# A change to a kernel

A Trainium2 kernel in raw Bass. Each change is traced through the code before it is run; then its result is given, and at the end why.

## The inputs

From the reference program:

~~~python
D_MODEL = 1024
BATCH = 1
SEQ = 256
DEPTH = 2
GRID_W = 64
CTX_LEN = 256
NORM_EPS = 1e-6
ROPE_BASE = 10000.0
NEG_INF = -1e30
A_HEADS = 8
A_KV_HEADS = 2
A_HEAD_DIM = 64
WINDOW = 128
A_BLOCK = 128
B_WIDTH = 512
B_GROUPS = 4
B_CHUNK = 128
C_HEADS = 8
C_Q_LORA = 384
C_KV_LORA = 256
C_NOPE = 64
C_ROPE = 32
C_V = 64
C_BLOCK = 128
D_WIDTH = 512
D_CONV = 3
N_EXPERTS = 16
EXPERT_FF = 1024
EC_FACTOR = 2
A_Q_W = A_HEADS * A_HEAD_DIM
A_KV_W = A_KV_HEADS * A_HEAD_DIM
EVEN_CTX_COLS = 2 * A_KV_W
EVEN_IN = EVEN_CTX_COLS + A_Q_W + 2 * B_WIDTH
EVEN_OUT = A_Q_W + B_WIDTH
ODD_CTX_COLS = C_KV_LORA + C_ROPE
ODD_IN = ODD_CTX_COLS + C_Q_LORA + 3 * D_WIDTH
ODD_OUT = C_HEADS * C_V + D_WIDTH
N_EVEN = (DEPTH + 1) // 2
N_ODD = DEPTH // 2
HEAD_DIM = 64
DIL_GROUPS = ((128, 1), (512, 4), (2048, 16))
HEADS_PER_DIL_GROUP = 4
N_HEADS_A = HEADS_PER_DIL_GROUP * len(DIL_GROUPS)
N_HEADS_B = 6
N_HEADS_C = 6
N_HEADS = N_HEADS_A + N_HEADS_B + N_HEADS_C
ROPE_THETA = 500000.0
def setup_inputs(seed=0):
    out = dict(first_inputs(seed))
    for name, value in second_inputs(seed + 1).items():
        if name != "x":
            out[name + "_2"] = value
    return out
def setup_inputs(seed=0):
    import zlib
    import numpy as np
    out = dict(_drawn_inputs(seed))
    spreads = {}
    factors = {'mod_b': 3.142,
     'norm2_g': 2.799,
     'ev_sink': 8.0,
     'ev_sgu_norm_g': 4.486,
     'od_q_norm_g': 8.0,
     'od_kv_norm_g': 8.0}
    for name, (base, spread) in spreads.items():
        noise = np.random.default_rng([zlib.crc32(name.encode()), seed]).standard_normal(out[name].shape)
        drawn = base * np.exp(spread * noise) if base else spread * noise
        out[name] = jnp.asarray(drawn.astype(out[name].dtype))
    for name, factor in factors.items():
        out[name] = (out[name] * factor).astype(out[name].dtype)
    return out
~~~

## The kernel

This version passes the check below. Parts that the changes do not touch are left out, as marked.

~~~python
from contextlib import ExitStack
import itertools
import numpy as np
import concourse.bass as bass
from concourse import mybir
F32 = mybir.dt.float32
F32R = mybir.dt.float32r
ALU = mybir.AluOpType
ACT = mybir.ActivationFunctionType
AX = mybir.AxisListType
P = 128
D = 1024
# ... lines 13 to 17 left out
CHUNK = 4096
SLOTS = 6
BANKS = 8
NCOL = CHUNK // KD
GRID_W = 64
N_EXP = 16
CAP = 2 * SEQ // N_EXP
PER_GROUP = P // CAP
GROUPS = N_EXP // PER_GROUP
# ... lines 27 to 45 left out
def steps_of(n, stages):
    last = max(lag for _, lag in stages)
    return [[(name, step - lag) for name, lag in stages if 0 <= step - lag < n] for step in range(n + last)]
# ... lines 49 to 102 left out
        for which, name, u in events:
# ... lines 104 to 113 left out
for at in (ATT_ACT, ATT_DVE):
# ... lines 115 to 117 left out
AB_AT = [sum(AB_EVENTS[:u]) for u in range(len(AB_UNITS))]
# ... lines 119 to 133 left out
def odz_schedule():
    before = None
    for c in ODZ_ORDER:
        for k in range(KD):
            yield "w", c, k
            if before is not None and k == 1:
                yield from (("z", before, t) for t in range(z_tiles("odz", before)))
        before = c
    yield "tail", None, None
    yield from (("z", before, t) for t in range(z_tiles("odz", before)))
# ... lines 144 to 153 left out
def moe_schedule():
    yield "gather", 0, None
    for g in range(GROUPS):
        for e in range(PER_GROUP):
# ... lines 158 to 165 left out
            yield "down", g, e
    yield "comb", GROUPS - 1, None
FF_ORDER = pipeline(N_FF, [("up", 0), ("down", 1)])
# ... lines 169 to 172 left out
def _tickets():
    turns = [0] * BANKS
    at = {ALL_BANKS: 0, GEMM_BANKS: 0, ATT_BANKS: 0, LAST_BANK: 0, MID_BANKS: 0}
# ... lines 176 to 183 left out
    for layer in range(2):
# ... lines 185 to 211 left out
        else:
            stage("n1x", 4, GEMM_BANKS)
            stage("n1c", 4, MID_BANKS)
            for c in ODZ_ORDER:
                for t, bank in enumerate(ODZ_BANKS[c]):
# ... lines 217 to 249 left out
    before = list(turns)
    at[ALL_BANKS] = 0
# ... lines 252 to 256 left out
        for which, name, u in ATT_EVENTS.get(piece, ()):
            stage(which, b2_tickets(which, name, u), ATT_BANKS)
    at[ALL_BANKS] = 4
# ... lines 260 to 264 left out
    for which, j in FF_ORDER:
        stage(which, [(j, m) for m in range(4)] if which == "up" else [(j, t, h) for t in range(TT) for h in range(2)])
    TURNS_PER_LAYER[:] = [now - then for now, then in zip(turns, before)]
# ... lines 268 to 270 left out
CHUNK_AT = {}
CHUNK_LAP = {}
SLOT_OF = []
SPARE_SLOTS = (4, 5)
# ... lines 275 to 278 left out
EXTRA = (("moe0", 6), ("moe1", 6), ("moe1", 7), ("moe1", 8))
RING_SLOTS = {"moe0": (3, 1, 4, 5, 0, 2), "odd": (2, 3, 1, 0), "moe1": (2, 3, 4, 5, 1, 0)}
B2_SLOTS = (1, 0, 2, 3)
def _chunks():
    def put(key, slot):
        CHUNK_AT[key] = len(SLOT_OF)
        SLOT_OF.append(slot)
    ring = {name: itertools.cycle(slots) for name, slots in RING_SLOTS.items()}
    for c in range(MOD_EARLY):
        put(("mod0", c), EARLY_SLOTS[c])
    for n in range(2):
        put(("evz", EVZ_ORDER[n]), EVZ_SLOTS[n])
    mods = [(f"mod{layer}", c) for layer, c in EV_MODS.values()]
    for n, key in enumerate(mods):
        put(key, MOD_SLOTS[n])
        if n == 5:
            put(("evz", EVZ_ORDER[2]), EVZ_SLOTS[0])
        elif n == 9:
            put(("evz", EVZ_ORDER[3]), EVZ_SLOTS[1])
        elif n == 15:
            put(("mix0", 0), MIX0_SLOTS[0])
    put(("mix0", 1), MIX0_SLOTS[1])
    in_ring = [("moe0", k) for k in range(6 * N_EXP)] + [("odz", c) for c in ODZ_ORDER] + [("ukv", 0)]
    for key in in_ring + [("mix1", c) for c in range(2)] + [("moe1", k) for k in range(6 * N_EXP)]:
        put(key, None if key in EXTRA else next(ring.get(key[0], ring["odd"])))
    first = len(SLOT_OF)
    lap = [("qkv", c) for c in QKV_ORDER] + [("merge", c) for c in range(8)] + [("wo", c) for c in range(3)] + FF_ORDER
    assert len(lap) % SLOTS == len(lap) % len(B2_SLOTS) == 0
    CHUNK_LAP["b2"] = len(lap) // SLOTS
    for layer in range(B2_LAYERS):
        for n, key in enumerate(lap):
            if layer == 0:
                CHUNK_AT[key] = len(SLOT_OF)
# ... lines 312 to 325 stand in the diff
Z_PIECES = [(name, c, k) for name, c in Z_CHUNKS for k in range(KD)]
Z_AT = {piece: n for n, piece in enumerate(Z_PIECES)}
Z_BUFS = {"evz": 3, "mix0": 3, "odz": 3, "mix1": 3}
EARLY_SPLIT = 2
Z_FIRST = {name: min(n for n, x in enumerate(Z_PIECES) if x[0] == name) for name in Z_BUFS}
Z_USED_UP_TO = [sum(k < KD - 1 for _, _, k in Z_PIECES[:n + 1]) for n in range(len(Z_PIECES))]
def early_split(name, c, k):
    return name != "mix0" and Z_AT[name, c, k] < Z_FIRST[name] + EARLY_SPLIT
def z_before(name, n):
    if name == "mix0" and n < Z_FIRST["mix0"] + Z_BUFS["mix0"]:
        return {0: Z_FIRST["mix0"] - 2, 1: Z_FIRST["mix0"] - 1}.get(n - Z_FIRST["mix0"])
    return n - Z_BUFS[name] if n - Z_BUFS[name] >= Z_FIRST[name] else None
LAST_TOGETHER = 3
def in_tail(name, c, k):
    return name in ("mix0", "mix1") and c == 1 and k >= KD - LAST_TOGETHER
def z_width(name, c):
    return {("evz", 3): 256, ("odz", 4): OD_TAIL}.get((name, c), 512)
PIECE = 1024
PIECES_PER_CHUNK = CHUNK // PIECE
PIECE_BUFS = 3
ATT_CHUNKS = [("qkv", c) for c in QKV_ORDER]
MLP_CHUNKS = [("merge", c) for c in range(8)] + [("wo", c) for c in range(3)] + FF_ORDER
BRANCHES = ((0, 2), (2, 5), (5, 8))
def fills_last(name, k, m):
    last = m == PIECES_PER_CHUNK - 1
    if name == "merge" and k % 4 == 3:
        return ("merge", (k // 4, "branch", 0 if m == 0 else 2, 1)) if m == 0 or last else None
    if name == "merge":
        return ("merge", (k // 4, "gate", k % 4, 1)) if last else None
    if name == "up":
        return ("up", (k, m))
    if name == "down":
        return ("down", (k, 1, 1)) if last else None
    return (name, (k, 1)) if last else None
PIECES = [(name, k, m) for name, k in ATT_CHUNKS + MLP_CHUNKS for m in range(PIECES_PER_CHUNK)]
PIECE_AT = {piece: n for n, piece in enumerate(PIECES)}
assert len(PIECES) % PIECE_BUFS == 0
USED_UP_TO = [sum(fills_last(*x) is None for x in PIECES[:n + 1]) for n in range(len(PIECES))]
def split_order(chunks):
    before = None
    for name, k in chunks:
        for m in range(PIECES_PER_CHUNK):
            yield "piece", name, k, m
            if m == 1 and before:
                yield "out", *before, None
            elif m == 2 and before:
                yield "late", *before, None
# ... lines 373 to 376 left out
            if (name, k, m) == ("up", 0, 0):
                yield "early", None, None, None
        before = (name, k)
    yield "out", *before, None
    yield "late", *before, None
# ... lines 382 to 421 left out
SMALL_W = ROUTER + 2 * KD * N_EXP + N_EXP
# ... lines 423 to 447 left out
B2_AH, B2_OH, B2_OL, B2_WH, B2_WL = 9216, 3072, 5120, 13312, 16384
FINAL_G = (5120, 1024)
NMIX_PARTS = (range(0, 2), range(2, 4), range(4, 8))
NMLP_EARLY = range(0, 6)
def program(nc, stream, base_c, small_c, ccols, x_in, modb, ev_pack, od_rope, od_pack, b2_masks, b2_rope, gains, out):
    with ExitStack() as ctx:
        def sb(name, shape):
            return ctx.enter_context(nc.sbuf_tensor(name, shape, F32))
        sems = {}
        def sem(name):
            if name not in sems:
                sems[name] = ctx.enter_context(nc.semaphore(name))
            return sems[name]
        ring = sb("ring", [P, SLOTS, CHUNK])
        ring_at = nc.sbuf_base - 4 * SLOTS * CHUNK
        X = sb("x", [P, 2 * TT, D])
        base = sb("base", [P, BASE_W])
        small = sb("small", [P, SMALL_W])
        sc = sb("silu_c", [P, KD, 32])
        modc = sb("mod_columns", [P, 2, 4, KD, 2])
        A1, B1, A2, B2 = ([modc[:, layer, n] for layer in range(2)] for n in range(4))
        stat = sb("statistics", [P, 584])
        arena_at = nc.sbuf_base
        arena = sb("arena", [P, ARENA])
        psum = [ctx.enter_context(nc.psum_tensor(f"bank{b}", [P, 512], F32)) for b in range(BANKS)]
        slot_loaded = [sem(f"slot_loaded{s}") for s in range(SLOTS)]
        slot_free = [sem(f"slot_free{s}") for s in range(SLOTS)]
        filled_sem = [sem(f"filled{b}") for b in range(BANKS)]
        drained_sem = [sem(f"drained{b}") for b in range(BANKS)]
        def region(off, *shape):
            n = int(np.prod(shape))
            v = arena[:, off:off + n]
            if len(shape) == 2:
                return v.rearrange("p (a b) -> p a b", a=shape[0])
            if len(shape) == 3:
                return v.rearrange("p (a b c) -> p a b c", a=shape[0], b=shape[1])
            return v
        def parts(name, off, *shape):
            return nc.alloc_sbuf_tensor_at(name, [P, *shape], F32R, offset=arena_at + 4 * off)
        ident = base[:, IDENT:IDENT + P]
        tri_le = base[:, TRI_LE:TRI_LE + P]
        tri_ge = base[:, TRI_GE:TRI_GE + P]
        ones = base[:, ONES:ONES + P]
        iota = base[:, IOTA:IOTA + CAP]
        def gain(off, n=KD):
            return small[:, off:off + n]
        def bank(name, key):
            return psum[BANK_OF[name, key]]
        def chunk(name, k):
            return ring[:, slot_of(CHUNK_AT[name, k]), :]
        def piece_of(name, k, m):
# ... lines 499 to 501 left out
            else:
                kts = 1 if name == "down" else 2
# ... lines 504 to 515 left out
            def vacant(self, name, key):
                if self.turn((name, key)):
                    self.eng.wait_ge(drained_sem[BANK_OF[name, key]], self.turn((name, key)))
# ... lines 519 to 585 left out
        spare_ring = ring[:, len(B2_SLOTS):SLOTS, :].rearrange("p a b -> p (a b)")
# ... lines 587 to 639 left out
        z_weights = {name: [[parts(f"{name}_{part}{n}", at, 512) for part, at in zip(("high", "low"), ats)] for n, ats in enumerate(places)]
                     for name, places in (("evz", EV_WEIGHTS), ("odz", OD_WEIGHTS), ("mix0", MIX_WEIGHTS), ("mix1", MIX1_WEIGHTS))}
        c1_hi, c1_lo = parts("mixed1_high", CAT1_HI, KD, SEQ), parts("mixed1_low", CAT1_LO, KD, SEQ)
        def extra_halves(n):
            return [region(at, CHUNK // 2) if at is not None else X[:, TT:2 * TT, :].rearrange("p a b -> p (a b)") for at in EXTRA_AT[n]]
        def moe_rows(moe, at, k, rows):
            if (moe, at) in EXTRA:
                half = extra_halves(EXTRA.index((moe, at)))[2 * k // rows]
                return half.rearrange("p (k n) -> p k n", k=rows // 2)[:, k % (rows // 2)]
            return chunk(moe, at).rearrange("p (k n) -> p k n", k=rows)[:, k]
        in_ring = ring_at + 4 * (SPARE_SLOTS[0] * CHUNK + SPARE_W)
        z_weights["evz"].append([nc.alloc_sbuf_tensor_at(f"evz_{part}2", [P, 512], F32R, offset=in_ring + 4 * 512 * n)
                                 for n, part in enumerate(("high", "low"))])
        in_ring = ring_at + 4 * (SPARE_SLOTS[0] * CHUNK + SPARE_ODW)
        z_weights["odz"].append([nc.alloc_sbuf_tensor_at(f"odz_{part}2", [P, 512], F32R, offset=in_ring + 4 * 512 * n)
                                 for n, part in enumerate(("high", "low"))])
        def z_piece(name, c, k):
            w = z_width(name, c)
            return chunk(name, c)[:, k * w:(k + 1) * w], *(v[:, 0:w] for v in z_weights[name][(Z_AT[name, c, k] - Z_FIRST[name]) % Z_BUFS[name]])
        mx, nm, ls, l, rl = (stat[:, 34 * n:34 * n + 34] for n in range(5))
        ss, rstd = stat[:, 170:178], stat[:, 178:186]
        bn, mv = stat[:, 186:210], stat[:, 210:218]
        lg, lge, lgs = stat[:, 218:282], stat[:, 282:346], stat[:, 346:354]
        pos = stat[:, 354:418]
        mkT = stat[:, 418:482]
        mx2 = stat[:, 482:522]
        ev_nsink = mx2[:, 0:8]
        layer_gain = stat[:, 522:538]
        ss2, rstd2 = stat[:, 538:544], stat[:, 544:550]
        root4, eps, final_col = stat[:, 550:554], stat[:, 554:555], stat[:, 555:563]
        mix_scale, mlp_scale = stat[:, 563:565], stat[:, 565:567]
        n_squares = [0]
        block = ctx.enter_context(nc.Block())
        @block.sync
        def _(sp):
            for dst, src, name in ((sc, ccols, "c_in"), (base, base_c, "base_in"), (small, small_c, "small_in"), (X, x_in, "x_in")):
                sp.dma_start(dst[:], src).then_inc(sem(name), 16)
            sp.wait_ge(sem("mod_clear"), 1)
            for q in range(4):
                sp.dma_start(mrow[32 * q:32 * q + 2, :], modb[0, q]).then_inc(sem("modb_in"), 16)
            for n in range(N_CHUNKS):
# ... lines 681 to 689 stand in the diff
        @block.gpsimd
        def _(pool):
            def load(dst, src, name):
                pool.dma_start(dst, src).then_inc(sem(name), 16)
            Banks(pool).filled("mod0", MOD_EARLY - 1)
            load(spare(SPARE_WIN, EV_WINDOWS), ev_pack[:, 0:EV_WINDOWS], "ev_in2")
            pool.wait_ge(sem("z_w_hi"), 1)
            load(region(EV_SGUW, EV_PACK_W - EV_WINDOWS), ev_pack[:, EV_WINDOWS:], "ev_in")
            pool.wait_ge(sem("mod_saved"), 1)
            Banks(pool).filled("modcol0", 1)
            for q in range(4):
                load(mrow[32 * q:32 * q + 2, :], modb[1, q], "modb_in2")
            def load_extra(n, half):
                at, size = CHUNK_AT[EXTRA[n]], CHUNK // 2
                load(extra_halves(n)[half], stream[at][:, half * size:(half + 1) * size], f"extra_in{n}")
            Banks(pool).drained("sgu", 3)
            load_extra(0, 0)
            pool.wait_ge(sem("z_used"), Z_USED_UP_TO[Z_AT["mix0", 1, 3]])
            load_extra(0, 1)
            x_done(pool, 0, 2 * TT - 1)
            load(region(OD_SHIFT, 4 * P + 3 * 512), od_pack, "od_in")
            load(region(OD_ROPE, 4 * 16), od_rope, "od_in2")
            Banks(pool).filled("odatt", ("o", len(OD_UNITS) - 1))
            for n in (2, 3):
                for half in range(2):
                    load_extra(n, half)
# ... lines 716 to 722 left out
            x_done(pool, 1, TT - 1)
            load(region(B2_MASK, 1792), b2_masks, "b2_in")
            load(region(B2_ROPE, 4 * 8), b2_rope, "b2_in2")
            pool.wait_ge(sem("b2_merged"), B2_LAYERS * 4)
            load(final_g[1], gains[1], "fg_in")
        @block.tensor
        def _(pe):
            b = Banks(pe)
            state = {"layer": 0}
            owed = []
            def mm(o, lhsT, rhs, start, stop, sig=None):
                ins = pe.matmul(o, lhsT, rhs, start=start, stop=stop)
                if sig is not None:
                    ins.then_inc(sig, 1)
                elif owed:
                    ins.then_inc(slot_free[owed.pop(0)], 1)
            def turn(o, in_, n=P, sig=None):
                ins = pe.transpose(o, in_, base[0:n, IDENT:IDENT + n])
                if sig is not None:
                    ins.then_inc(sig, 1)
                elif owed:
                    ins.then_inc(slot_free[owed.pop(0)], 1)
# ... lines 745 to 750 stand in the diff
                while owed:
                    pe.drain().then_inc(slot_free[owed.pop(0)], 1)
            def norm(name, xn, tiles, ready, count, ks=range(KD)):
                for t in range(tiles):
                    pe.wait_ge(ready, count - tiles + t + 1)
                    for k in ks:
                        if t == 0:
                            b.vacant(name, k)
                        turn(bank(name, k)[:, t * P:(t + 1) * P], xn[:, t, k * P:(k + 1) * P],
                             sig=fills(name, k) if t == tiles - 1 else None)
            def product(name, key, lhs, rhs, kts, width, sig=True, col=0):
                o = bank(name, key)[:, col:col + width]
                for n in range(kts):
                    mm(o, lhs(n), rhs(n), n == 0, n == kts - 1, fills(name, key) if sig and n == kts - 1 else None)
            def z_product(name, c, k):
                tiles, n = z_tiles(name, c), Z_AT[name, c, k]
                if k == 0:
                    for t in range(tiles):
                        b.vacant(name, (c, t))
                pe.wait_ge(sem("z_w_lo"), n + 1)
                if n < Z_FIRST[name] + KD and name == "mix0" and k < EV_PAIRS:
                    pe.wait_ge(sem("cat_lo"), k + 1)
# ... lines 773 to 778 left out
                for t in range(tiles):
                    width = z_width(name, c) if t < TT or name != "odz" else KV_LORA + KR
                    o = bank(name, (c, t))[:, 0:width]
                    cols = slice(t * P, (t + 1) * P)
                    for q, (x, w) in enumerate(((high, wh), (high, wl), (low, wh))):
# ... lines 784 to 791 left out
            def z_tail(name, c):
# ... lines 793 to 795 left out
                for t in range(tiles):
                    cols = slice(t * P, (t + 1) * P)
                    for k in ks:
# ... lines 799 to 801 left out
                        for q, (x, w) in enumerate(((high, wh), (high, wl), (low, wh))):
# ... lines 803 to 809 left out
            def mod_chunk(layer, c):
                name = f"mod{layer}"
                arrived(name, c)
# ... lines 813 to 819 left out
            def mod_cols(layer, half):
                name = f"modcol{layer}"
                b.vacant(name, half)
                for n, v in enumerate(((1, 0), (4, 3))[half]):
                    for cc in range(2):
                        at = (2 * n + cc) * P
                        turn(bank(name, half)[:, at:at + P], mrow[:, (2 * v + cc) * P:(2 * v + cc + 1) * P],
                             sig=fills(name, half) if (n, cc) == (1, 1) else None)
# ... lines 828 to 853 left out
            def experts(layer):
# ... lines 855 to 862 left out
                for k in range(KD):
                    b.drained("n2_" + L, k)
                    at = ROUTER + (layer * KD + k) * N_EXP
# ... lines 866 to 872 left out
                ne = streams * N_EXP
# ... lines 874 to 894 left out
                    pe.wait_ge(sem("hot" + L), (g + 1) * tiles)
                    for k in range(KD):
                        b.vacant("gather" + L, (g, k))
                        for s in range(streams):
                            for t in range(TT):
                                tok = s * TT + t
                                mm(bank("gather" + L, (g, k))[:, s * P:(s + 1) * P], moe_xn[:, tok, k * P:(k + 1) * P], moe_oh[:, tok, :],
                                   t == 0, t == TT - 1,
                                   fills("gather" + L, (g, k)) if (s, t) == (streams - 1, TT - 1) else None)
                def gate_turns(g):
                    pe.wait_ge(sem("gated" + L), (g + 1) * tiles)
                    b.vacant(moe, (g, "gate"))
                    for t in range(tiles):
                        turn(bank(moe, (g, "gate"))[:, t * P:(t + 1) * P], moe_gw[:, t, :],
                             sig=fills(moe, (g, "gate")) if t == tiles - 1 else None)
                def combine(g):
                    b.drained(moe, (g, "gate"))
                    for n in range(2 * tiles):
                        t, c = n // 2, n % 2
                        if n == 0 and streams == 2:
                            pe.wait_ge(sem("gated_x"), (g + 1) * PER_GROUP)
                        elif n == (2 * TT if streams == 2 else 0):
                            b.drained(moe, (g, PER_GROUP - 1, "y"))
# ... lines 918 to 945 stand in the diff
                    for j in range(width // P):
                        turn(bank(moe, (g, e, f"t{c}"))[:, j * P:(j + 1) * P], moe_g[:, c, j * P:(j + 1) * P],
                             sig=fills(moe, (g, e, f"t{c}")) if j == width // P - 1 else None)
                def down(g, e, c, kts):
                    at = (g * PER_GROUP + e) * 6 + 4 + c
                    o = bank(moe, (g, e, "y"))
                    for kt in kts:
                        q, j = kt // (width // P), kt % (width // P)
                        lhs = moe_gtr[:, e % 2, c, j * P + q * rows:j * P + (q + 1) * rows]
                        for n in range(parts):
                            last = c == 1 and kt == 3 and n == parts - 1
                            mm(o[n * rows:(n + 1) * rows, 0:yw], lhs, moe_rows(moe, at, kt, 4)[:, n * yw:(n + 1) * yw],
                               c == 0 and kt == 0, c == 1 and kt == 3, fills(moe, (g, e, "y")) if last else None)
                for what, g, e in moe_schedule():
                    if what == "gather":
                        gather(g)
                    elif what == "comb":
                        if layer == 0 and g == GROUPS - 1:
                            for n in range(4):
                                v = 2 + 3 * (n // 2)
                                mod_row("modrow1", n, mrow[:, 2 * v * P:(2 * v + 2) * P], 0)
                        combine(g)
                    elif what == "gate":
                        gate_turns(g)
                    elif what == "head":
                        hidden(g, e, "a0", 0)
                        hidden(g, e, "b0", 1)
                        hidden(g, e, "a1", 2)
                    elif what == "body":
                        turn_hidden(g, e, 0)
# ... lines 976 to 992 stand in the diff
                mod_chunk(0, c)
            pe.wait_ge(sem("base_in"), 16)
            norm("n1_0", xn4, 4, sem("xn"), 4, range(KD - 1))
            mod_chunk(0, MOD_EARLY - 1)
            b.drained("mod0", MOD_EARLY - 1)
            mod_cols(0, 0)
            norm("n1_0", xn4, 4, sem("xn"), 4, [KD - 1])
            def ev_columns(j):
                if j in (0, 3):
                    pe.wait_ge(sem("ev_rope"), 1 if j == 0 else 2)
                    for t in range(TT, 4):
                        b.drained("evz", (2 if j == 0 else 3, t))
                b.vacant("evqk", j)
                for t in range(4):
                    turn(bank("evqk", j)[:, t * P:(t + 1) * P], ev_vkq[:, t, (j + 1) * P:(j + 2) * P],
                         sig=fills("evqk", j) if t == 3 else None)
            def ev_scores(u):
                j, t = EV_UNITS[u]
                b.drained("evqk", 0)
                b.drained("evqk", 1 + j)
                first, n = ev_keys(u)[0] * P, len(ev_keys(u)) * P
                for key in ev_tickets("s", u):
                    b.vacant("evatt", key)
                for e in range(2):
                    r = slice(64 * e, 64 * e + 64)
# ... lines 1018 to 1029 left out
            def ev_out(u):
# ... lines 1031 to 1036 left out
                for n, kt in enumerate(ev_keys(u)):
                    for e in range(2):
                        cols = slice(64 * e, 64 * e + 64)
                        last = kt == 3
                        mm(bank("evatt", ("o", u))[cols, 0:P], ev_vkq[:, kt, cols], ev_pt[:, e, n, :], n == 0, last,
                           fills("evatt", ("o", u)) if last and e == 1 else None)
# ... lines 1043 to 1050 left out
            for p in range(A_END):
# ... lines 1052 to 1066 left out
                if p == SGU_AT:
                    sgu()
                    owed.extend(SPARE_SLOTS)
# ... lines 1070 to 1075 left out
                if p == NEXT_COLUMNS:
                    b.drained("mod1", 11)
                    for half in range(2):
                        mod_cols(1, half)
# ... lines 1080 to 1130 left out
            arrived("ukv", 0)
# ... lines 1132 to 1155 left out
            owed.extend(SPARE_SLOTS)
# ... lines 1157 to 1175 left out
            for i in range(B2_LAYERS):
# ... lines 1177 to 1185 left out
                else:
                    x_turns("nmix", range(KD), lambda k, t: b.drained("down", (N_FF - 1, t, k // 4), 1))
                def nmlp_turns(ks):
                    x_turns("nmlp", ks, lambda k, t: b.drained("wo", (k // 3, t)))
                def split_piece(name, k, m, products):
# ... lines 1191 to 1193 left out
                    for n, (xh, xl, kt, cols, o, start, stop, ticket) in enumerate(products):
                        passes = [(xh, wh[:, kt, cols]), (xh, wl[:, kt, cols]), (xl, wh[:, kt, cols])]
                        for q, (x, w) in enumerate(passes):
# ... lines 1197 to 1204 left out
                def by_tokens(name, k, m, xh, xl, key, span, width):
                    out = []
                    for kt in (2 * m, 2 * m + 1):
                        for t in range(TT):
                            first, last = span(kt)
                            ticket = (name, key(kt, t))
                            cols = slice(t * P, (t + 1) * P)
                            out.append((xh[:, kt, cols], xl[:, kt, cols], kt - 2 * m, slice(0, width), bank(*ticket)[:, 0:width],
                                        kt == first, kt == last - 1, ticket if kt == last - 1 else None))
# ... lines 1214 to 1229 left out
                def softmax_pair(kind, u):
# ... lines 1231 to 1233 left out
                    if kind == "s":
# ... lines 1235 to 1237 left out
                        for n, (first, end) in enumerate(ab_banks(unit)):
                            at = first
                            while at < end:
                                pair, t, kt = blocks[at]
                                kts = sum(x[0:2] == (pair, t) for x in blocks[at:end])
                                for e in range(2):
                                    key = (kind, u, e, n)
                                    r = slice(64 * e, 64 * e + 64)
# ... lines 1246 to 1258 left out
                    else:
# ... lines 1260 to 1265 left out
                        for r, (first, end) in enumerate(ab_rows(unit)):
# ... lines 1267 to 1273 left out
                def stick_pair(kind, j):
# ... lines 1275 to 1278 left out
                    if kind == "s":
                        columns_ready([pair])
                        for kt in range(TT):
                            for e in range(2):
                                r = slice(64 * e, 64 * e + 64)
# ... lines 1284 to 1365 left out
                def down_ff(j):
                    pe.wait_ge(sem("b2_hidden"), i * (2 * N_FF) + 2 * j + 2)
                    for t in range(TT):
                        for h in range(2):
                            b.vacant("down", (j, t, h))
                    for m in range(PIECES_PER_CHUNK):
                        last = m == PIECES_PER_CHUNK - 1
                        k = j % 2 * 4 + m
                        split_piece("down", j, m, [(o_hi[:, k, t * P:(t + 1) * P], o_lo[:, k, t * P:(t + 1) * P], 0,
                                                    slice(h * 512, (h + 1) * 512), bank("down", (j, t, h))[:, :], m == 0, last,
                                                    ("down", (j, t, h)) if last else None) for h in range(2) for t in range(TT)])
# ... lines 1377 to 1380 left out
        def _(act):
# ... lines 1382 to 1390 left out
            def warm_up(before):
                act.activation(ss[:, 0:1], eps, ACT.Sqrt).then_inc(sem("warm"), 1)
                act.wait_ge(sem("warm"), before + 1)
# ... lines 1394 to 1403 left out
            def norm_out(name, dst, tiles, scale, shift):
                for k in range(0, KD, 2):
                    b.filled(name, k)
                    for s in range(tiles // TT):
                        cols = slice(s * SEQ, (s + 1) * SEQ)
# ... lines 1409 to 1411 left out
            def norm_split(name, scale, shift, before, first):
                for k in range(0, KD + 2, 2):
                    if k < KD:
                        b.filled(name, k)
                        if k >= 4:
                            act.wait_ge(sem("z_tok_lo"), before + k - 3)
                        for s in range(2):
                            cols = slice(s * SEQ, (s + 1) * SEQ)
# ... lines 1420 to 1430 left out
            def stream_split(name, s, tok, halves=range(2)):
                cols = slice(s * SEQ, (s + 1) * SEQ)
                for half in halves:
                    j = 2 * half
                    b.filled(name, j)
                    for k in (2 * j, 2 * j + 1):
                        if half:
# ... lines 1438 to 1441 left out
                    for k in range(4 * half, 4 * half + 4):
# ... lines 1443 to 1447 left out
            def z_split(name, c, k):
                n = Z_AT[name, c, k]
                if k == 0:
                    at = CHUNK_AT[name, c]
                    act.wait_ge(slot_loaded[slot_of(at)], 16 * loads_of(at))
                before = z_before(name, n)
                if before is not None:
                    name0, c0, k0 = Z_PIECES[before]
                    if k0 == KD - 1:
                        b.filled(name0, (c0, z_tiles(name0, c0) - 1))
                    else:
                        act.wait_ge(sem("z_used"), Z_USED_UP_TO[before])
# ... lines 1460 to 1482 left out
            def experts(layer):
# ... lines 1484 to 1491 left out
                act.activation(lge[:, 0:tiles * N_EXP], lg[:, 0:tiles * N_EXP], ACT.Exp).then_inc(sem("lgt_exp"), 1)
# ... lines 1493 to 1496 left out
                for what, g, e in moe_schedule():
# ... lines 1498 to 1505 left out
                    elif what == "down":
# ... lines 1507 to 1576 left out
            b.drained("moe0", (GROUPS - 1, PER_GROUP - 1, "y"))
# ... lines 1578 to 1648 left out
            for i in range(B2_LAYERS):
# ... lines 1650 to 1658 left out
                def x_ready(t):
                    if i == 0:
                        x_done(act, 1, t)
                    else:
                        for h in range(2):
                            b.drained("down", (N_FF - 1, t, h), 1)
                def split_weights(name, k, m):
                    p = PIECE_AT[name, k, m]
                    if m == 0:
                        n = b2_chunk(name, k, i)
                        act.wait_ge(slot_loaded[slot_of(n)], 16 * loads_of(n))
                    if p >= PIECE_BUFS:
                        before = fills_last(*PIECES[p - PIECE_BUFS])
                        if before:
                            b.filled(*before)
# ... lines 1674 to 1683 left out
                def attention(kind, name, u):
# ... lines 1685 to 1702 left out
                    elif kind == "out":
                        which, j, t = AB_UNITS[u]
                        for r, key in enumerate(b2_tickets("ab", "o", u)):
# ... lines 1706 to 1722 left out
                    else:
# ... lines 1724 to 1726 left out
                        half = slice(4 * u, 4 * u + 4)
                        copy(o_hi[:, half, :], b2_ocat[:, half, :], sem("ocat_hi"))
# ... lines 1729 to 1739 left out
                for what, name, k, m in split_order(ATT_CHUNKS + MLP_CHUNKS):
# ... lines 1741 to 1753 left out
                    elif what == "early":
# ... lines 1755 to 1760 left out
                    elif what == "out" and name == "qkv":
                        at = slice(k % 3 * 512, (k % 3 + 1) * 512)
# ... lines 1763 to 1789 left out
            square_sums(X, region(B2_JUNK2, TT, D), TT, lambda t: [b.drained("down", (N_FF - 1, t, h)) for h in range(2)])
        @block.vector
        def _(dve):
# ... lines 1793 to 1801 left out
            def norm_out(name, tiles, dst, scale, shift):
                for k in range(1, KD, 2):
                    b.filled(name, k)
                    for s in range(tiles // TT):
                        cols = slice(s * SEQ, (s + 1) * SEQ)
# ... lines 1807 to 1809 left out
            def norm_split(name, scale, shift, before, first):
                for k in range(1, KD + 2, 2):
                    if k < KD:
                        b.filled(name, k)
                        if k >= 4:
                            dve.wait_ge(sem("z_tok_lo"), before + k - 3)
                        for s in range(2):
                            cols = slice(s * SEQ, (s + 1) * SEQ)
# ... lines 1818 to 1820 left out
                    if k > 1:
                        for m in (k - 3, k - 2):
                            dve.wait_ge(sem("z_tok_hi"), before + m + 1)
# ... lines 1824 to 1839 left out
            def mod_cols(layer, half):
                name = f"modcol{layer}"
                b.filled(name, half)
                cols = bank(name, half)[:, :].rearrange("p (v k r) -> p v k r", v=2, k=KD)
                g = gain((G_N1, G_N2)[half] + layer * KD).unsqueeze(2).to_broadcast([P, KD, 2])
                dve.scalar_tensor_tensor(out=modc[:, layer, 2 * half], in0=cols[:, 0, :, 0:2], scalar=1.0, in1=g, op0=ALU.add, op1=ALU.mult)
                dve.tensor_copy(modc[:, layer, 2 * half + 1], cols[:, 1, :, 0:2]).then_inc(frees(name, half), 1)
                b.drained(name, half)
# ... lines 1848 to 1867 left out
            def mix_add(name, c, t):
                cols = slice(c * 512, (c + 1) * 512)
# ... lines 1870 to 1896 left out
            def experts(layer):
# ... lines 1898 to 1904 left out
                ne = streams * N_EXP
# ... lines 1906 to 1908 left out
                groups = lambda v: v[:, 0:tiles * N_EXP].rearrange("p (g e) -> p g e", g=tiles)
                each = lambda v: v[:, 0:tiles].unsqueeze(2).to_broadcast([P, tiles, N_EXP])
                logits = bank("logitT" + L, 0)[:, 0:32 * tiles].rearrange("p (g e) -> p g e", g=tiles)[:, :, 0:N_EXP]
# ... lines 1912 to 1938 left out
                def one_hot(g):
                    for weigh in (False, True):
                        if weigh and g:
                            b.filled(moe, (g - 1, "gate"))
                        for tok in range(tiles):
                            at = tok % TT * ne + tok // TT * N_EXP + g * PER_GROUP
# ... lines 1945 to 1964 left out
                def gated_out(g, e):
                    b.filled(moe, (g, e, "y"))
                    rows_of = slice(e * CAP, (e + 1) * CAP)
                    for s in range(streams):
                        for n in range(parts):
                            at, cols = n * rows + s * CAP, slice(n * yw, (n + 1) * yw)
# ... lines 1971 to 1977 left out
                for what, g, e in moe_schedule():
# ... lines 1979 to 1990 left out
                    elif what == "down":
# ... lines 1992 to 2011 left out
            def ev_divide(u):
                cols, n = slice(2 * u, 2 * u + 2), len(ev_keys(u)) * P
# ... lines 2014 to 2020 left out
            def ev_max(u):
                j, t = EV_UNITS[u]
                first, n = ev_keys(u)[0] * P, len(ev_keys(u)) * P
                cols = slice(2 * u, 2 * u + 2)
# ... lines 2025 to 2062 left out
            def sgu_out(t):
                b.filled("sgu", t)
                b.drained("evz", (0, t))
                for g in range(4):
                    cols = slice(g * P, (g + 1) * P)
# ... lines 2068 to 2070 left out
            def after_slot(p):
# ... lines 2072 to 2099 left out
                if p == NEXT_COLUMNS:
                    for half in range(2):
                        mod_cols(1, half)
# ... lines 2103 to 2118 left out
            def stream_split(name, s, tok, halves=range(2)):
                cols = slice(s * SEQ, (s + 1) * SEQ)
                for half in halves:
                    j = 2 * half + 1
                    b.filled(name, j)
                    for k in (2 * j, 2 * j + 1):
                        if half:
# ... lines 2126 to 2129 left out
                    for k in range(4 * half, 4 * half + 4):
# ... lines 2131 to 2228 left out
            for i in range(B2_LAYERS):
# ... lines 2230 to 2287 left out
                def attention(kind, name, u):
# ... lines 2289 to 2293 left out
                    elif kind == "max":
                        unit, cols = AB_UNITS[u], slice(AB_AT[u], AB_AT[u] + AB_EVENTS[u])
                        banks = b2_tickets("ab", "s", u)
                        for e in range(2):
                            for n, ((first, end), mask) in enumerate(b2_masks_of(unit)):
# ... lines 2299 to 2312 left out
                    elif kind == "divide":
                        cols = slice(AB_AT[u], AB_AT[u] + AB_EVENTS[u])
                        dve.wait_ge(sem("b2_p"), i * sum(AB_EVENTS) + AB_AT[u] + AB_EVENTS[u])
# ... lines 2316 to 2321 left out
                    elif kind == "c_scores":
                        zm, sp = b2_c[u][:, :, 0:384], b2_c[u][:, :, 384:768]
# ... lines 2324 to 2329 left out
                        dve.scalar_tensor_tensor(out=sp, in0=zm, scalar=-1.0, in1=zm, op0=ALU.mult, op1=ALU.min).then_inc(sem("c_abs"), 1)
                    elif kind == "c_softplus":
                        zm, sp = b2_c[u][:, :, 0:384], b2_c[u][:, :, 384:768]
                        dve.wait_ge(sem("c_ln"), i * C_PAIRS + u + 1)
                        dve.scalar_tensor_tensor(out=sp, in0=zm, scalar=0.0, in1=sp, op0=ALU.max, op1=ALU.add)\
# ... lines 2335 to 2341 left out
                    else:
                        dve.wait_ge(sem("ocat_hi"), i * 2 + u + 1)
                        half = slice(4 * u, 4 * u + 4)
                        low_part(o_lo[:, half, :], b2_ocat[:, half, :], o_hi[:, half, :], sem("ocat_lo"))
                def split_bank(name, j, high, low, sig):
                    dve.wait_ge(sig, i * 4 + j + 1)
                    at = slice(2 * j, 2 * j + 2)
# ... lines 2349 to 2363 left out
                for what, name, k, m in split_order(ATT_CHUNKS + MLP_CHUNKS):
# ... lines 2365 to 2377 left out
                    elif what == "early":
# ... lines 2379 to 2389 left out
                    elif what == "out" and name == "wo":
                        at, w = sum(WO_PIECES[:k]), WO_PIECES[k]
# ... lines 2392 to 2411 left out
                    elif what == "late" and name == "up":
                        for n in range(2):
                            dve.wait_ge(sem("hidden_hi"), i * (2 * N_FF) + 2 * k + n + 1)
                            at = slice(k % 2 * 4 + 2 * n, k % 2 * 4 + 2 * n + 2)
                            low_part(o_lo[:, at, :], b2_sq[:, n, :].rearrange("p (m q) -> p m q", m=2), o_hi[:, at, :], sem("b2_hidden"))
                    elif what == "out" and name == "down":
                        for h in range(2):
                            for t in range(TT):
                                b.filled("down", (k, t, h))
                                if k:
                                    b.drained("down", (k - 1, t, h))
                                x = X[:, t, h * 512:(h + 1) * 512]
                                dve.scalar_tensor_tensor(out=x, in0=bank("down", (k, t, h))[:, :], scalar=mlp_scale[:, t:t + 1], in1=x,
                                                         op0=ALU.mult, op1=ALU.add).then_inc(frees("down", (k, t, h)), 1)
            b.drained("down", (N_FF - 1, 1, 1))
# ... lines 2427 to 2430 left out
def _lay_out(a):
    f = np.float32
    stream = np.zeros((N_CHUNKS, P, CHUNK), f)
    def put(at, *parts):
        off = 0
        for part in parts:
            stream[at, :, off:off + part.shape[1]] = part
            off += part.shape[1]
    def columns(name, w, width=NCOL, first=0):
        for n in range(w.shape[1] // width):
            put(CHUNK_AT[name, first + n], _k_major(w[:, n * width:(n + 1) * width]))
# ... lines 2442 to 2448 left out
    for layer in range(2):
        columns(f"mod{layer}", a["mod_w"][layer])
        at = CHUNK_AT[f"moe{layer}", 0]
        for e in range(N_EXP):
# ... lines 2453 to 2458 left out
    put(CHUNK_AT["evz", 3], _k_major(in0[:, 1536:]))
    columns("mix0", out0)
    columns("odz", in1[:, :4 * NCOL])
    put(CHUNK_AT["odz", 4], _k_major(in1[:, 4 * NCOL:]), _k_major(a["od_w_uq"][0]))
    put(CHUNK_AT["ukv", 0], _k_major(a["od_w_ukv"][0]))
    columns("mix1", a["od_w_out"][0])
    per = CHUNK_LAP["b2"] * SLOTS
    for i in range(B2_LAYERS):
        w_in = a["w_in_2"][i]
        w_out = np.concatenate([a["w_out_a_2"][i], a["w_out_b_2"][i], a["w_out_c_2"][i]], 0)
        for c in range(9):
            put(CHUNK_AT["qkv", c] + i * per, _k_major(w_in[:, c * NCOL:(c + 1) * NCOL]))
        for c in range(2):
            cols = slice(c * NCOL, (c + 1) * NCOL)
            put(CHUNK_AT["merge", 4 * c + 3] + i * per, _k_major(w_out[:, cols]))
            for g in range(3):
                put(CHUNK_AT["merge", 4 * c + g] + i * per, _k_major(w_in[:, 3 * B2_W + g * D:3 * B2_W + (g + 1) * D][:, cols]))
        at = 0
        for c, w in enumerate(WO_PIECES):
            put(CHUNK_AT["wo", c] + i * per, _k_major(a["w_o_2"][i][:, at:at + w]))
            at += w
        for j in range(N_FF):
            put(CHUNK_AT["up", j] + i * per, _k_major(a["w_up_2"][i][:, j * 512:(j + 1) * 512]))
            put(CHUNK_AT["down", j] + i * per, _k_major(a["w_down_2"][i][j * 512:(j + 1) * 512]))
    const = shape_constants()
    cols = lambda v: v.reshape(-1, P).T
# ... lines 2485 to 2487 left out
    small += [_k_major(a["router_w"][i]) for i in range(2)] + [np.zeros((P, N_EXP), f)]
    return {
        "stream": stream,
# ... lines 2491 to 2514 left out
~~~

## The check

Each version is built for the chip and then run in the instruction-level simulator with its race detector on. The run must end, and the outputs must be finite and agree with the reference within bounds. A version can fail by a data race, a semaphore race, a deadlock, NaN or inf, wrong values, a read of memory that it has not written, or a refusal by the build. The simulator fills memory that was never written with NaN and refuses most reads of bytes that still belong to an earlier tile.

## Change 1, to the kernel above

~~~diff
--- before.py
+++ after.py
@@ -312,14 +312,22 @@
             SLOT_OF.append(B2_SLOTS[n % len(B2_SLOTS)])
     return first, len(SLOT_OF)
 B2_FIRST, N_CHUNKS = _chunks()
-LOADS_OF = [SLOT_OF[:n + 1].count(s) for n, s in enumerate(SLOT_OF)]
+HALVED = [CHUNK_AT["moe0", 0] <= n < CHUNK_AT["moe0", 0] + 6 * N_EXP or CHUNK_AT["moe1", 0] <= n < CHUNK_AT["moe1", 0] + 6 * N_EXP
+          for n in range(N_CHUNKS)]
+LOADS_OF = [sum(1 + HALVED[m] for m in range(n + 1) if SLOT_OF[m] == s) for n, s in enumerate(SLOT_OF)]
 def slot_of(n):
     return SLOT_OF[n]
-def loads_of(n):
-    return LOADS_OF[n]
-def freed_for(n):
-    lent = (SLOT_OF[n] in SPARE_SLOTS) * ((n >= CHUNK_AT["moe0", 0]) + (n >= CHUNK_AT["moe1", 0]))
-    return LOADS_OF[n] - 1 + lent
+def loads_of(n, half=1):
+    return LOADS_OF[n] - (HALVED[n] and half == 0)
+def lent_before(n):
+    return (SLOT_OF[n] in SPARE_SLOTS) * ((n >= CHUNK_AT["moe0", 0]) + (n >= CHUNK_AT["moe1", 0]))
+def freed_for(n, half):
+    before = [m for m in range(n) if SLOT_OF[m] == SLOT_OF[n]]
+    if not before:
+        return 0
+    last = before[-1]
+    early = HALVED[n] and half == 0 and HALVED[last] and lent_before(n) == lent_before(last)
+    return LOADS_OF[last] + lent_before(n) - early
 def b2_chunk(name, k, layer):
     return CHUNK_AT[name, k] + layer * (CHUNK_LAP["b2"] * SLOTS)
 Z_CHUNKS = [("evz", c) for c in EVZ_ORDER] + [("mix0", c) for c in range(2)] + [("odz", c) for c in ODZ_ORDER] + [("mix1", c) for c in range(2)]
@@ -681,9 +689,12 @@
                 s = slot_of(n)
                 if s is None:
                     continue
-                if loads_of(n) > 1:
-                    sp.wait_ge(slot_free[s], freed_for(n))
-                sp.dma_start(ring[:, s, :], stream[n]).then_inc(slot_loaded[s], 16)
+                parts_of = 2 if HALVED[n] else 1
+                for half in range(parts_of):
+                    cols = slice(half * CHUNK // parts_of, (half + 1) * CHUNK // parts_of)
+                    if freed_for(n, half):
+                        sp.wait_ge(slot_free[s], freed_for(n, half))
+                    sp.dma_start(ring[:, s, cols], stream[n][:, cols]).then_inc(slot_loaded[s], 16)
             sp.wait_ge(sem("result"), TT)
             sp.dma_start(out.rearrange("a (t p) d -> p (a t) d", p=P), xn4[:, 0:TT, :]).then_inc(sem("stored"), 16)
             sp.wait_ge(sem("stored"), 16)
@@ -745,6 +756,9 @@
             def arrived(name, k):
                 n = CHUNK_AT[name, k]
                 pe.wait_ge(slot_loaded[slot_of(n)], 16 * loads_of(n))
+            def half_arrived(name, k, half):
+                n = CHUNK_AT[name, k]
+                pe.wait_ge(slot_loaded[slot_of(n)], 16 * loads_of(n, half))
             def used(name, k):
                 owed.append(slot_of(CHUNK_AT[name, k]))
             def settle():
@@ -918,28 +932,31 @@
                         b.vacant("comb" + L, (g, n))
                         mm(bank("comb" + L, (g, n))[:, :], moe_gtst[:, t * P:(t + 1) * P],
                            moe_yst[:, t // TT, c * 512:(c + 1) * 512], True, True, fills("comb" + L, (g, n)))
-                def chunk_in(at):
+                def half_in(at, half):
                     if (moe, at) in EXTRA:
                         pe.wait_ge(sem(f"extra_in{EXTRA.index((moe, at))}"), 32)
                     else:
-                        arrived(moe, at)
-                def chunk_done(at):
+                        half_arrived(moe, at, half)
+                def half_done(at):
                     if (moe, at) not in EXTRA:
                         used(moe, at)
                 def hidden(g, e, key, c):
                     at = (g * PER_GROUP + e) * 6 + c
-                    chunk_in(at)
-                    b.vacant(moe, (g, e, key))
                     xs = moe_x(streams)[:, :, e].rearrange("p k s c -> p k (s c)")
                     o = bank(moe, (g, e, key))
                     for k in range(KD):
+                        if k % 4 == 0:
+                            half_in(at, k // 4)
+                        if k == 0:
+                            b.vacant(moe, (g, e, key))
                         if e == 0 and c == 0:
                             b.drained("gather" + L, (g, k))
                         for q in range(parts):
                             last = k == KD - 1 and q == parts - 1
                             mm(o[q * rows:(q + 1) * rows, 0:width], xs[:, k, :], moe_rows(moe, at, k, KD)[:, q * width:(q + 1) * width],
                                k == 0, k == KD - 1, fills(moe, (g, e, key)) if last else None)
-                    chunk_done(at)
+                        if k % 4 == 3:
+                            half_done(at)
                 def turn_hidden(g, e, c):
                     b.drained(moe, (g, e, f"b{c}"))
                     b.vacant(moe, (g, e, f"t{c}"))
@@ -976,17 +993,20 @@
                         hidden(g, e, "b1", 3)
                     else:
                         at = (g * PER_GROUP + e) * 6 + 4
-                        chunk_in(at)
+                        half_in(at, 0)
                         b.vacant(moe, (g, e, "y"))
                         b.drained(moe, (g, e, "t0"))
                         down(g, e, 0, (0, 1))
+                        half_done(at)
                         turn_hidden(g, e, 1)
+                        half_in(at, 1)
                         down(g, e, 0, (2, 3))
-                        chunk_done(at)
-                        chunk_in(at + 1)
+                        half_done(at)
                         b.drained(moe, (g, e, "t1"))
-                        down(g, e, 1, (0, 1, 2, 3))
-                        chunk_done(at + 1)
+                        for half in range(2):
+                            half_in(at + 1, half)
+                            down(g, e, 1, (2 * half, 2 * half + 1))
+                            half_done(at + 1)
                 settle()
             pe.wait_ge(sem("silu_c"), 1)
             for c in range(MOD_EARLY - 1):
~~~

### Trace

1. The diff, hunk by hunk.
 - Tables: `HALVED` marks the 96 chunks of moe0 and the 96 of moe1. `LOADS_OF` counts two loads for each marked chunk. `loads_of(n, half)`, `lent_before` and `freed_for(n, half)` replace the old thresholds on `slot_loaded` and `slot_free`.
 - Sync queue: a marked chunk is loaded by two DMAs of 2048 columns into `ring[:, s, cols]`, both `.then_inc(slot_loaded[s], 16)`.
 - Tensor queue helper: `half_arrived` waits on `slot_loaded` with the half's threshold.
 - `hidden`: waits at k = 0 and k = 4, and appends to `owed` at k = 3 and k = 7.
 - The down branch: waits and releases by half for chunks `at` and `at + 1`.

2. Do the columns match the rows that the matmuls read? `moe_rows` cuts 4096 columns into `rows` parts. In `hidden`, rows = 8, so each k takes 512 columns; k 0..3 lie in columns 0..2047 and k 4..7 in 2048..4095. In `down`, rows = 4, so each kt takes 1024 columns; kt 0, 1 lie in half 0 and kt 2, 3 in half 1. Every read comes after the wait named for its half, and the DMA source `stream[n][:, cols]` has the same columns. The shapes agree, [128, 2048] on both sides.

3. Do the release counts balance? An unhalved chunk gives one load and, through `used`, one increment of `slot_free`. A halved chunk gives two loads. `hidden` calls `half_done` twice. The down branch calls `half_done(at)` after (0, 1), again after (2, 3), and `half_done(at + 1)` twice. That is two for each chunk, matching `1 + HALVED[m]`. An `EXTRA` chunk has slot None: it is skipped by the loader, `half_done` does nothing for it, and its entry counts towards no real slot.

4. Could half 0 be overwritten before its readers finish? Let the last occupant be halved with `LOADS_OF[last]` = L. Half 0 waits for L - 1 plus lent, the release after the occupant's first half; half 1 waits for L plus lent. A release rides on the next `mm` or `turn` without its own signal, which is issued later. The Trainium skill's TensorE page says matmuls start and complete in program order, so that increment implies the earlier reads are finished. Where `last` is not halved, or where a lent slot's extra release falls between the two, `early` is False and the full count is required. The overwrite side closes.

5. Could the sync queue stick? Each new wait asks for no more than the complete release of the previous occupant, which the old single wait also needed, and half 0 asks for one less only where the release exists. The waits go in n order as before. At the end of `experts`, `settle()` drains what is owed. No cycle appears.

6. What of the other users of `loads_of`? `z_split` and `split_weights` wait for `16 * loads_of(at)` with the default half = 1, the full count for the slot. For unmarked chunks that is the total after their single load, which follows all earlier halves. These waits remain exact.

7. Now the arrival wait for half 0. Take moe0 chunk 0, slot 3, the first of `RING_SLOTS["moe0"]`. Its previous occupant was loaded before moe0 and is not halved. So `freed_for(n, 0)` equals `freed_for(n, 1)`. The sync queue waits once in effect, issues half 0, finds the second wait already met, and issues half 1 at once. Let F be the loads of slot 3 before this. The semaphore stands at 16F, and both DMAs will add 16.

8. `hidden(0, 0, "a0", 0)` calls `half_in(0, 0)`, which is `pe.wait_ge(slot_loaded[3], 16 * (F + 1))`, since `loads_of(n, 0)` is F + 2 - 1. Which increments meet it? Sixteen from half 0 would. So would ten from half 0 and six from half 1, or any other mixture. Is there a line that makes half 1's DMA wait for half 0's completion? Between the two `dma_start` calls stands only `sp.wait_ge(slot_free[s], ...)`, which counts releases by the tensor queue of the previous occupant, nothing about the new load.

9. Does being on one queue order them? The Trainium skill's DMA page says a DMA is split over up to 16 engines that finish independently, that completion is not FIFO per issuing engine, and that two DMAs in flight sharing one semaphore let a wait for the first pass early through the second's increments, with stale partitions seen as a result. It asks for one semaphore per in-flight slot. Here the slot holds two in-flight DMAs and one semaphore.

10. Was such a pair possible before? In the old loader, a second load into a slot waited for `slot_free`, and the release came from readers that had waited for the first load. So at most one DMA was outstanding on each `slot_loaded`. Among other shared semaphores, `modb_in` takes four DMAs and `extra_in{n}` two; the printed wait on the latter is for 32, the full total, which no mixture meets early. The intermediate threshold is new with this diff.

11. A middle trip: moe0 chunk 7 falls in slot 3 again, following halved chunk 0. Half 0 waits for the first release, half 1 for the second. The second release comes from chunk 0's own readers, which is soon after the first and does not depend on chunk 7's half 0 having landed. Half 1 can thus be issued with half 0 outstanding, and the same wait is ambiguous. The moe1 trips repeat this. The half 1 waits, for the full total, are exact.

12. Weighing: columns, release counts, overwrite order and progress all close. The open point is the wait for `16 * loads_of(n, 0)`, met by increments of either of two unordered DMAs. It arises at the first halved chunk whatever the schedule. A data race on columns 0..2047 of the slot is its consequence, since the matmuls would read bytes not proven landed, but the semaphore's ambiguity comes first. The forecast is a semaphore race on `slot_loaded`.

Verdict before the run: it fails with a semaphore race (chance of passing: 10 in 100).

### Result

The version failed with a semaphore race.

~~~text
SemaphoreRace: PE (I-3279) waits for semaphore $103 slot_loaded3 >= 176, which can be met by SP (I-149) (incremented it to 176) and also by SP (I-151) (incremented it to 192): on hardware the wait may pass after either.
~~~

## Trying a fix

Steps 8 and 9 found this. PE (I-3279) needs slot_loaded3 at 176, or 16 * 11; SP (I-149) reaches it and SP (I-151), reaching 192, can also feed it. Half 0 needs its own semaphore per slot, with arrival counts kept apart from release counts.

~~~diff
--- before.py
+++ after.py
@@ -319,5 +319,5 @@
     return SLOT_OF[n]
 def loads_of(n, half=1):
-    return LOADS_OF[n] - (HALVED[n] and half == 0)
+    return sum(SLOT_OF[m] == SLOT_OF[n] and (half == 1 or HALVED[m]) for m in range(n + 1))
 def lent_before(n):
     return (SLOT_OF[n] in SPARE_SLOTS) * ((n >= CHUNK_AT["moe0", 0]) + (n >= CHUNK_AT["moe1", 0]))
@@ -480,4 +480,5 @@
         psum = [ctx.enter_context(nc.psum_tensor(f"bank{b}", [P, 512], F32)) for b in range(BANKS)]
         slot_loaded = [sem(f"slot_loaded{s}") for s in range(SLOTS)]
+        half_loaded = [sem(f"half_loaded{s}") for s in range(SLOTS)]
         slot_free = [sem(f"slot_free{s}") for s in range(SLOTS)]
         filled_sem = [sem(f"filled{b}") for b in range(BANKS)]
@@ -695,5 +696,6 @@
                     if freed_for(n, half):
                         sp.wait_ge(slot_free[s], freed_for(n, half))
-                    sp.dma_start(ring[:, s, cols], stream[n][:, cols]).then_inc(slot_loaded[s], 16)
+                    landed = half_loaded if half < parts_of - 1 else slot_loaded
+                    sp.dma_start(ring[:, s, cols], stream[n][:, cols]).then_inc(landed[s], 16)
             sp.wait_ge(sem("result"), TT)
             sp.dma_start(out.rearrange("a (t p) d -> p (a t) d", p=P), xn4[:, 0:TT, :]).then_inc(sem("stored"), 16)
@@ -759,5 +761,6 @@
             def half_arrived(name, k, half):
                 n = CHUNK_AT[name, k]
-                pe.wait_ge(slot_loaded[slot_of(n)], 16 * loads_of(n, half))
+                landed = slot_loaded if half else half_loaded
+                pe.wait_ge(landed[slot_of(n)], 16 * loads_of(n, half))
             def used(name, k):
                 owed.append(slot_of(CHUNK_AT[name, k]))
~~~

Each arrival semaphore now has one load in flight per slot: the next half 0 waits for a release that follows the wait on the previous half 0, and slot_loaded advances once per chunk. LOADS_OF still counts both releases of a halved chunk. The risks are six more semaphores against an unprinted total, and a left-out line that uses loads_of for another count. Both look modest, so a pass is likely. Chance of passing: 87 in 100.

The patched version passed the check.

The run confirms the separate semaphores and the two counts, and the six added semaphores did not stop the build; the patched version was not run on a chip. The patch cures the fault: each half is now awaited on a count that the other cannot raise. It gives up none of the column split or the early `slot_free` waits. No run tested a hunk alone. The printed code shows no other place to mend.

## Why change 1 failed

A wait for a count of DMA increments is safe from an uncounted increment only if that increment is ordered after the wait, or after the increments that the wait counted. Half 1's increments had neither order. Before the change, a slot's next load waited for a release by readers that had waited for the load before it.

The Trainium skill's DMA page reports stale partitions on trn2 from such sharing; that was not run here.

The trace in hindsight. The forecast was right, by the right cause; steps 8 and 9 decided it. One sentence is false: step 11 ends by calling every half 1 wait exact. In the down branch the first release of chunk `at` can ride on a turn of `turn_hidden` that has no signal of its own (where `width // P` is above 1), issued before `half_in(at, 1)`. Half 0 of the slot's next chunk could then be in flight on `slot_loaded` together with half 1, so the full total was ambiguous there too. The patched version's `half_loaded` removes that as well. If the reported wait is the first halved chunk in slot 3, F is 10; the message does not name the chunk. The patched version keeps the column split and `freed_for(n, half)` unchanged, so its pass agrees with steps 2 to 5 in the simulator. The stale read that step 12 names as a consequence was not run.

To carry over. When one load is split into several DMAs so that a reader can start early, check for each wait, for a part or for the full count, whether another part or a later load can raise the same semaphore by increments that are ordered neither after the wait nor after the increments that it counts.
